# A change to a kernel

A Trainium2 kernel in raw Bass. Each change is traced through the code before it is run; then its result is given, and at the end why.

## The inputs

From the reference program:

~~~python
D_MODEL = 1024
BATCH = 1
SEQ = 512
DEPTH = 1
DEC_BATCH = 8
DEC_SEQ = 8
PAST_LEN = 4096
PAGE_SIZE = 128
D_MIX = D_MODEL
D_POOL = D_MIX // 2
D_CONV = D_MIX - D_POOL
POOL_WINDOWS = (2, 4, 8, 16)
N_POOL_GROUPS = len(POOL_WINDOWS)
POOL_GROUP = D_POOL // N_POOL_GROUPS
POOL_STATE = max(POOL_WINDOWS) - 1
CONV_HEADS = 8
CONV_HEAD_DIM = D_CONV // CONV_HEADS
CONV_W = 3
D_IN = D_POOL + 3 * D_CONV
N_EXPERT_GROUPS = 4
EXPERTS_PER_GROUP = 8
N_EXPERTS = N_EXPERT_GROUPS * EXPERTS_PER_GROUP
TOP_K_IN_GROUP = 2
D_EXPERT = D_MODEL // 2
DEEPNORM_ALPHA = (2.0 * DEPTH) ** 0.25
DEEPNORM_BETA = (8.0 * DEPTH) ** -0.25
LN_EPS = 1e-5
kernel_name = "hymba_pool_shortconv_hiermoe_step"
_drawn_inputs = setup_inputs
def setup_inputs(seed: int = 0) -> dict:
    key = jax.random.key(seed)
    ks = jax.random.split(key, 20)
    f32 = jnp.float32
    nrm = lambda k, shape, s: jax.random.normal(k, shape, f32) * s
    return {
        "x_prompt": nrm(ks[0], (BATCH, SEQ, D_MODEL), 1.0),
        "x_sample": nrm(ks[1], (DEC_BATCH, DEC_SEQ, D_MODEL), 1.0),
        "state_pool": nrm(ks[2], (DEC_BATCH, POOL_STATE, D_POOL), 1.0),
        "state_conv": nrm(ks[3], (DEC_BATCH, CONV_W - 1, D_CONV), 1.0),
        "w_in": nrm(ks[4], (D_MODEL, D_IN), D_MODEL ** -0.5),
        "w_pool_map": nrm(ks[5], (N_POOL_GROUPS, POOL_GROUP, POOL_GROUP), POOL_GROUP ** -0.5),
        "pool_scale": 1.0 + nrm(ks[6], (D_POOL,), 0.02),
        "conv_w": nrm(ks[7], (CONV_W, D_CONV), CONV_W ** -0.5),
        "w_out": nrm(ks[8], (D_MIX, D_MODEL), D_MIX ** -0.5 * DEEPNORM_BETA),
        "ln1_g": 1.0 + nrm(ks[9], (D_MODEL,), 0.02),
        "ln1_b": nrm(ks[10], (D_MODEL,), 0.02),
        "w_group": nrm(ks[11], (D_MODEL, N_EXPERT_GROUPS), D_MODEL ** -0.5),
        "b_group": nrm(ks[12], (N_EXPERT_GROUPS,), 0.01),
        "w_expert": nrm(ks[13], (D_MODEL, N_EXPERTS), D_MODEL ** -0.5),
        "b_expert": nrm(ks[14], (N_EXPERTS,), 0.01),
        "w1": nrm(ks[15], (N_EXPERTS, D_MODEL, D_EXPERT), D_MODEL ** -0.5),
        "w3": nrm(ks[16], (N_EXPERTS, D_MODEL, D_EXPERT), D_MODEL ** -0.5),
        "w2": nrm(ks[17], (N_EXPERTS, D_EXPERT, D_MODEL), D_EXPERT ** -0.5 * DEEPNORM_BETA),
        "ln2_g": 1.0 + nrm(ks[18], (D_MODEL,), 0.02),
        "ln2_b": nrm(ks[19], (D_MODEL,), 0.02),
    }
def setup_inputs(seed=0):
    import zlib
    import numpy as np
    out = dict(_drawn_inputs(seed))
    spreads = {}
    factors = {'pool_scale': 11.355, 'b_group': 8.0, 'b_expert': 22.51, 'ln2_g': 8.368, 'ln2_b': 8.213}
    for name, (base, spread) in spreads.items():
        noise = np.random.default_rng([zlib.crc32(name.encode()), seed]).standard_normal(out[name].shape)
        drawn = base * np.exp(spread * noise) if base else spread * noise
        out[name] = __import__('jax').numpy.asarray(drawn.astype(out[name].dtype))
    for name, factor in factors.items():
        out[name] = (out[name] * factor).astype(out[name].dtype)
    return out
~~~

## The kernel

This version passes the check below. Parts that the changes do not touch are left out, as marked.

~~~python
from contextlib import ExitStack
import concourse.bass as bass
from concourse import mybir
F32 = mybir.dt.float32
F32R = mybir.dt.float32r
BF16 = mybir.dt.bfloat16
I32 = mybir.dt.int32
ALU = mybir.AluOpType
ACT = mybir.ActivationFunctionType
AX = mybir.AxisListType
P = 128
D = 1024
KD = D // P
SEQ = 512
NB, NS = 8, 8
T = SEQ + NB * NS
HALF = T // 2
NT = 5
ROWS = [P, P, P, P, NB * NS]
DP = 512
NG = DP // P
HIST, CHIST = 15, 2
PV = HIST + SEQ
VEXT = PV + NB * (HIST + NS)
PU = CHIST + SEQ
UEXT = PU + NB * (CHIST + NS)
VTAIL = HIST * (1 + NB)
UTAIL = CHIST * (1 + NB)
EG, EPG = 4, 8
E = EG * EPG
NR = EG + E
F = 512
KF = F // P
SLOTS = 64
XTILES = (2 * T) // SLOTS
TILES = E + XTILES
NQ = (T - 1) // SLOTS
ALPHA = 2.0 ** 0.25
EPS = 1e-5
RING = 3
BLK = KD * F
FH = F // 2
DH = D // 2
KH = KD // 2
B1, B3, BY, BX, BXT, BHT = range(6)
def build(nc, x_prompt, x_sample, state_pool, state_conv, w_in, w_pool_map, pool_scale, conv_w, w_out,
          ln1_g, ln1_b, w_group, b_group, w_expert, b_expert, w1, w3, w2, ln2_g, ln2_b,
          y_prompt, y_sample, pool_prompt, conv_prompt, pool_sample, conv_sample):
    ctx = ExitStack()
    with ctx:
        def sb(name, shape, dt=F32):
            return ctx.enter_context(nc.sbuf_tensor(name, shape, dt))
        def sem(name):
            return ctx.enter_context(nc.semaphore(name))
        sums_dram = nc.dram_tensor("expert_sums", (T + SLOTS, D), F32).ap()
        x_tok = sb("x_tok", [P, NT, D])
        def parts(stack, name, *shape):
            return stack.enter_context(nc.sbuf_tensor(name, [P, *shape], F32R))
        with ExitStack() as early:
            xT = [parts(early, f"xT_{part}", KD, T) for part in ("high", "low")]
            w_part = [parts(early, f"w_in_{part}", 2, KD, P) for part in ("high", "low")]
            mix_high = parts(early, "mix_high", KD, T)
            parts(early, "untouched", 6 * BLK - 3 * KD * T - 4 * KD * P)
            wout_high0 = parts(early, "w_out_high0", KD, DP)
            wout_low = [parts(early, f"w_out_low{h}", KD, DP) for h in range(2)]
        with ExitStack() as early:
            wout_high1 = parts(early, "w_out_high1", KD, DP)
        wout_part = [[wout_high0, wout_low[0]], [wout_high1, wout_low[1]]]
        blocks = sb("blocks", [P, 9, BLK])
        with ExitStack() as early:
            mix_low = parts(early, "mix_low", KD, T)
        mix_part = [mix_high, mix_low]
        io = sb("io", [P, 6, D])
        equal = sb("equal", [P, 2 * NT, SLOTS])
        w_router = sb("w_router", [P, KD, NR])
        b_router = sb("b_router", [P, NR])
        ln1 = sb("ln1", [P, 2, D])
        ident = sb("ident", [P, P])
        before = sb("before", [P, P], BF16)
        ones = sb("ones", [P, P], BF16)
        iota = sb("iota", [P, SLOTS])
        rev = sb("rev", [P, EPG])
        edges = sb("edges", [P, NQ])
        tokval = sb("tokval", [P, NT])
        pad_row = sb("pad_row", [P, 1])
        chan = sb("chan", [P, NG, 4])
        w_map = sb("w_map", [P, NG, P])
        logits = sb("logits", [P, NT, NR])
        stats = sb("stats", [P, 2, 6])
        mv = sb("mv", [P, 2])
        rstd = sb("rstd", [P, NT, 2])
        std = sb("std", [P, 1])
        eps = sb("eps", [P, 2])
        gates = sb("gates", [P, NT, 2])
        rel = sb("rel", [P, 2 * NT])
        slot_row = sb("slot_row", [P, TILES], I32)
        slot_gate = sb("slot_gate", [P, TILES])
        scatter_idx = sb("scatter_idx", [P, 1], I32)
        extra = sb("extra", [1, XTILES + 1], I32)
        w1_slot = [blocks[:, b, :].rearrange("p (k f) -> p k f", k=KD) for b in (0, 3, 7)]
        w3_slot = [blocks[:, b, :].rearrange("p (k f) -> p k f", k=KD) for b in (1, 4, 8)]
        w2_slot = [blocks[:, b, :].rearrange("p (k d) -> p k d", k=KF) for b in (2, 5, 6)]
        ye = [io[:, u, :] for u in range(RING)]
        win_a = blocks[:, 7, :].rearrange("p (k c) -> p k c", k=KD)
        win_b = blocks[:, 8, :].rearrange("p (k c) -> p k c", k=KD)
        area = blocks[:, 5:7, :].rearrange("p a b -> p (a b)")
        at = 0
        vext = [area[:, at + i * VEXT:at + (i + 1) * VEXT] for i in range(2)]
        wsum = [area[:, at + (2 + i) * VEXT:at + (3 + i) * VEXT] for i in range(2)]
        pooled = area[:, at + 4 * VEXT:at + 4 * VEXT + T]
        io_flat = io[:, :, :].rearrange("p a b -> p (a b)")
        mixT = io_flat[:, 0:2 * NG * T].rearrange("p (j t) -> p j t", j=2 * NG)
        at = 2 * NG * T
# ... lines 114 to 126 left out
        at = 2 * NG * T
# ... lines 128 to 135 left out
            def take(*shape):
                n = 1
                for s in shape:
                    n *= s
                a = next(a for a in areas if a[0] + n <= a[1])
                a[0] += n
                v = io_flat[:, a[0] - n:a[0]]
                names = ["a", "b", "c", "d"][:len(shape)]
                if len(shape) > 1:
                    v = v.rearrange(f"p ({' '.join(names)}) -> p {' '.join(names)}",
                                    **dict(zip(names[1:], shape[1:])))
                return v
# ... lines 148 to 153 left out
        past_cnt = take(E, NQ)
# ... lines 155 to 162 left out
        pos, quot, base, expert, tile_no, col = [take(NT * 2) for _ in range(6)]
# ... lines 164 to 168 left out
        SHARED = 2
# ... lines 170 to 173 left out
        ps = ctx.enter_context(nc.psum_tensor("ps", [P, 8, 512], F32))
# ... lines 175 to 212 left out
        w2_loaded = [sem(f"w2_loaded{u}") for u in range(RING)]
        matched, rel_moved = sem("matched"), sem("rel_moved")
        loads_due = sem("loads_due")
        hot_ready = sem("hot_ready")
        fetched, xe_kept = sem("fetched"), sem("xe_kept")
        xe_turned, xeT_ready = sem("xe_turned"), sem("xeT_ready")
        h1_done = sem("h1_done")
        h_done, silu_ready, h_ready = sem("h_done"), sem("silu_ready"), sem("h_ready")
        h_turned, hT_ready = sem("h_turned"), sem("hT_ready")
        y_done, ylo_kept, yhi_kept = sem("y_done"), sem("ylo_kept"), sem("yhi_kept")
        index_ready, issued = sem("index_ready"), sem("issued")
        scattered = sem("scattered")
        ln2_loaded = sem("ln2_loaded")
        total_loaded = [sem(f"total_loaded{j}") for j in range(NT)]
        bias_ready, centred = sem("bias_ready"), sem("centred")
        gained = sem("gained")
        dve_out, pool_out = sem("dve_out"), sem("pool_out")
        out_stored = sem("out_stored")
        step = sem("step")
        block = ctx.enter_context(nc.Block())
        def wait(eng, semaphore, value):
            if not (isinstance(value, int) and value == 0):
                eng.wait_ge(semaphore, value)
        turn_banks = [4, 5, 0, 1, 2, 3, 4, 5, 2, 3]
        def token_rows(tensor_prompt, tensor_sample, j):
            if j < NT - 1:
                return tensor_prompt[0, j * P:(j + 1) * P, :]
            return tensor_sample.rearrange("b s d -> (b s) d")
        @block.sync
        def _(sp):
            win = w_in.rearrange("(p k) c -> p k c", k=KD)
            wout = w_out.rearrange("(j p) d -> p j d", p=P)
            def load_x(j):
                sp.dma_start(x_tok[0:ROWS[j], j, :], token_rows(x_prompt, x_sample, j)).then_inc(x_loaded[j], 16)
            def load_values(c):
                sp.dma_start(win_a[:, :, c * P:(c + 1) * P], win[:, :, c * P:(c + 1) * P]).then_inc(value_loaded[c], 16)
# ... lines 249 to 268 left out
            def load_w1(u, e):
                load_in(w1_slot[u], w1, e, w1_loaded[u])
            def load_w3(u, e):
                load_in(w3_slot[u], w3, e, w3_loaded[u])
            def load_in(slot, w, e, loaded):
                src = w[e] if isinstance(e, int) else w[bass.DynSlice(e, 1)].rearrange("e d f -> (e d) f")
                sp.dma_start(slot.rearrange("p (g c) f -> p g c f", g=2),
                             src.rearrange("(g p c) f -> p g c f", g=2, c=KH)).then_inc(loaded, 16)
            def load_w2(u, e):
                sp.dma_start(w2_slot[u], expert_w2(e)).then_inc(w2_loaded[u], 16)
            def expert_w2(e):
                src = w2[e] if isinstance(e, int) else w2[bass.DynSlice(e, 1)].rearrange("e f d -> (e f) d")
                return src.rearrange("(k p) d -> p k d", p=P)
# ... lines 282 to 304 left out
            def load_tile(u, n, seq):
# ... lines 306 to 316 left out
                load_w3(u, seq)
                sp.wait_ge(y_done, seq - 2)
                sp.sem_inc(loads_due, 1)
                sp.wait_ge(w1_loaded[u], own)
# ... lines 321 to 329 left out
            with sp.If(n_extra > 0):
                sp.wait_ge(y_done, E - 2)
                e = sp.value_load(extra[0:1, 0:1], min_val=0, max_val=E - 1)
                load_w1(2, e)
                load_w3(2, e)
                load_w2(2, e)
            with sp.If(n_extra > 1):
                with sp.Fori(1, n_extra) as v:
                    sp.wait_ge(y_done, v + E)
                    e = sp.value_load(extra[0:1, bass.DynSlice(v, 1)], min_val=0, max_val=E - 1)
                    load_w1(2, e)
                    load_w3(2, e)
                    load_w2(2, e)
            sp.wait_ge(y_done, E - 1)
            sp.dma_start(ln2[:, 0, :], ln2_g.partition_broadcast(P)).then_inc(ln2_loaded, 16)
            sp.dma_start(ln2[:, 1, :], ln2_b.partition_broadcast(P)).then_inc(ln2_loaded, 16)
            sp.wait_ge(scattered, n_extra * 16 + 16 * E)
            for j in range(NT):
                r = ROWS[j]
                sp.dma_start(total[0:r, j], sums_dram[j * P:j * P + r]).then_inc(total_loaded[j], 16)
            for j in (0, 2, 1, 3, 4):
                if j < SHARED:
# ... lines 352 to 357 left out
        def _(pe):
            x_view = x_tok[:, :, :].rearrange("p j (q k) -> p j k q", k=KD)
            pe.wait_ge(consts_made, 1)
            def turn_x(j):
                r = ROWS[j]
                pe.wait_ge(x_loaded[j], 16)
                for h in range(2):
                    if j >= 3:
                        pe.wait_ge(xT_low, (2, 6)[j - 3] + h - 1)
                    b = turn_banks[(2 * j + h) ]
                    for i in range(4):
                        mm = pe.transpose(ps[:, b, i * r:(i + 1) * r], x_view[0:r, j, 4 * h + i, :], ident[0:r, 0:r])
                    mm.then_inc(x_turned, 1)
            for j in range(4):
                turn_x(j)
            def turn_rows():
                pe.wait_ge(rows_loaded, 80)
                for g in range(NG):
                    mm = pe.transpose(ps[:, 6, g * 120:(g + 1) * 120], pool_rows[0:120, g * P:(g + 1) * P],
                                      ident[0:120, 0:120])
                mm.then_inc(rows_turned, 1)
                for g in range(NG):
                    pe.transpose(ps[:, 7, g * 4:(g + 1) * 4], chan_rows[0:4, g * P:(g + 1) * P], ident[0:4, 0:4])
                    mm = pe.transpose(ps[:, 7, 16 + g * 16:32 + g * 16], conv_rows[0:16, g * P:(g + 1) * P],
                                      ident[0:16, 0:16])
                mm.then_inc(rows_turned, 1)
# ... lines 384 to 401 left out
            def pool_map(g):
                pe.wait_ge(pooled_ready, g + 1)
                if g:
                    pe.wait_ge(map_kept, g)
                else:
                    pe.wait_ge(rows_kept, 2)
                for h in range(2):
                    mm = pe.matmul(ps[:, 6 + h, 0:HALF], w_map[:, g, :], pooled[:, h * HALF:(h + 1) * HALF],
                                   start=True, stop=True)
                mm.then_inc(map_done, 1)
            def turn_tail(tail, n):
                for g in range(NG):
                    pe.transpose(ps[0:n, 4, g * P:(g + 1) * P], tail[:, g, 0:n], ident[:, :])
                    mm = pe.transpose(ps[0:NB * n, 5, g * P:(g + 1) * P], tail[:, g, n:n + NB * n], ident[:, :])
                mm.then_inc(tail_turned, 1)
# ... lines 417 to 453 left out
            def turn_x1(j):
                r = ROWS[j]
                pe.wait_ge(x1_ready, j + 1)
                if j:
                    pe.wait_ge(x1T_ready, 2 * j)
                else:
                    pe.wait_ge(tail_kept, 2)
                for k in range(KD):
                    mm = pe.transpose(ps[:, 4 + k // 4, (k % 4) * r:(k % 4 + 1) * r], x_view[0:r, j, k, :],
                                      ident[0:r, 0:r])
                    if k % 4 == 3:
                        mm.then_inc(x1_turned, 1)
            def route(j):
                r = ROWS[j]
                pe.wait_ge(x1T_ready, 2 * j + 2)
                if j >= 2:
                    pe.wait_ge(logits_kept, j - 1)
                for k in range(KD):
                    mm = pe.matmul(ps[0:r, 6 + j % 2, 0:NR], x1T[:, k, 0:r], w_router[:, k, :],
                                   start=(k == 0), stop=(k == KD - 1))
                mm.then_inc(logits_done, 1)
# ... lines 475 to 490 left out
            def keep_warm(products):
                for _ in range(products):
                    pe.matmul(ps[:, 0, 0:P], ident[:, :], ident[:, :], start=True, stop=True)
# ... lines 494 to 502 left out
            mm.then_inc(count_done, 1)
            def fetch(seq, i, before_last=None):
                pe.wait_ge(hot_ready, seq + 1)
                for j in range(NT):
                    if before_last and j == NT - 1:
                        before_last()
                    for g in range(2):
                        mm = pe.matmul(ps[64 * g:64 * g + 64, BX, :], hot[i][:, j, :], x_tok[:, j, g * DH:(g + 1) * DH],
                                       start=(j == 0), stop=(j == NT - 1))
                mm.then_inc(fetched, 1)
            def turn_tile(seq):
                pe.wait_ge(xe_kept, seq + 1)
                v = xe.rearrange("p (q c) -> p c q", c=KH)
                for c in range(KH):
                    mm = pe.transpose(ps[:, BXT, c * P:(c + 1) * P], v[:, c, :], ident[:, :])
                mm.then_inc(xe_turned, 1)
            def hidden(u, n, seq, in_between=None):
                pe.wait_ge(xeT_ready, seq + 1)
                for w, loaded, done, b in ((w1_slot[u], w1_loaded[u], h1_done, B1), (w3_slot[u], w3_loaded[u], h_done, B3)):
                    pe.wait_ge(loaded, n * 16 + 16)
                    for k in range(KD):
                        x = xeT[:, k % KH, k // KH * SLOTS:(k // KH + 1) * SLOTS]
                        for g in range(2):
                            mm = pe.matmul(ps[64 * g:64 * g + 64, b, 0:FH], x, w[:, k, g * FH:(g + 1) * FH],
                                           start=(k == 0), stop=(k == KD - 1))
                    mm.then_inc(done, 1)
                    if in_between and done is h1_done:
                        in_between()
            def turn_hidden(seq):
                pe.wait_ge(h_ready, seq + 1)
                for c in range(2):
                    mm = pe.transpose(ps[:, BHT, c * P:(c + 1) * P], h_rows[:, c * P:(c + 1) * P], ident[:, :])
                mm.then_inc(h_turned, 1)
            def down(u, n, seq, halfway=None):
                pe.wait_ge(w2_loaded[u], n * 16 + 16)
                wait(pe, ylo_kept, seq)
                wait(pe, yhi_kept, seq)
                pe.wait_ge(hT_ready, seq + 1)
                for k in range(KF):
                    if halfway and k == KF // 2:
                        halfway()
                    for g in range(2):
                        mm = pe.matmul(ps[64 * g:64 * g + 64, BY, :], hT[:, k % 2, k // 2 * SLOTS:(k // 2 + 1) * SLOTS],
                                       w2_slot[u][:, k, g * DH:(g + 1) * DH], start=(k == 0), stop=(k == KF - 1))
                mm.then_inc(y_done, 1)
            def tile(u, n, seq, following, in_between=None):
                hidden(u, n, seq, in_between)
                if following is None:
                    turn_hidden(seq)
                    down(u, n, seq)
                else:
                    fetch(seq + 1, following, lambda: turn_hidden(seq))
                    down(u, n, seq, lambda: turn_tile(seq + 1))
            def token_table():
                pe.wait_ge(table_rhs_ready, 1)
                for a in range(2 * NT):
                    for g in range(2):
                        mm = pe.matmul(ps[64 * g:64 * g + 64, 7, 0:2 * TILES], hot_col[:, a, :],
                                       slot_val[:, a, :, :].rearrange("p b c -> p (b c)"), start=(a == 0),
                                       stop=(a == 2 * NT - 1))
                mm.then_inc(table_done, 1)
# ... lines 564 to 582 left out
        def _(act):
            def copy(out, in_, **kw):
                return nc.scalar.activation(out, in_, ACT.Copy, **kw)
            def high_of_x(i):
                j, h = i // 2, i % 2
                r = ROWS[j]
                act.wait_ge(x_turned, i + 1)
                copy(xT[0][:, 4 * h:4 * h + 4, j * P:j * P + r],
                     ps[:, turn_banks[i], 0:4 * r].rearrange("p (k t) -> p k t", k=4)).then_inc(xT_high, 1)
            def high_of_w(c):
                part, g = c // NG, c % NG
                if part == 0:
                    act.wait_ge(value_loaded[g], 16)
                elif g == 0:
                    act.wait_ge(win_loaded[part - 1], 16)
                if c >= 2:
                    act.wait_ge(in_done, c - 1)
                copy(w_part[0][:, c % 2, :, :], (win_a, win_b)[part % 2][:, :, g * P:(g + 1) * P]).then_inc(w_high, 1)
            for i in range(6):
                high_of_x(i)
# ... lines 603 to 606 left out
            def keep_values(g):
                act.wait_ge(in_done, g + 1)
                if g >= 2:
                    act.wait_ge(pooled_ready, g - 1)
                    act.wait_ge(vtail_kept, g - 1)
                b = 2 * (g % 2)
                v = vext[g % 2]
                copy(v[:, HIST:HIST + HALF], ps[:, b, 0:HALF])
                copy(v[:, HIST + HALF:PV], ps[:, b + 1, 0:SEQ - HALF])
                copy(v[:, PV:VEXT].rearrange("p (b t) -> p b t", b=NB)[:, :, HIST:],
                     ps[:, b + 1, SEQ - HALF:HALF].rearrange("p (b t) -> p b t", b=NB)).then_inc(in_act, 1)
            def keep_map(g):
                act.wait_ge(map_done, g + 1)
                nc.scalar.activation(mixT[:, g, 0:HALF], ps[:, 6, 0:HALF], ACT.Identity, scale=chan[:, g, 3:4])
                nc.scalar.activation(mixT[:, g, HALF:T], ps[:, 7, 0:HALF], ACT.Identity,
                                     scale=chan[:, g, 3:4]).then_inc(map_kept, 1)
            def keep_c(g):
                act.wait_ge(in_done, NG + g + 1)
                b = 2 * (g % 2)
                copy(mixT[:, NG + g, 0:HALF], ps[:, b, 0:HALF])
                copy(mixT[:, NG + g, HALF:T], ps[:, b + 1, 0:HALF]).then_inc(in_act, 1)
            keep_values(0)
            high_of_w(2)
# ... lines 630 to 645 left out
            copy(wsum[0][0:HIST, 0:DP], ps[0:HIST, 4, :])
            copy(wsum[1][0:NB * HIST, 0:DP], ps[0:NB * HIST, 5, :]).then_inc(tail_kept, 1)
            act.wait_ge(tail_kept, 1)
            act.dma_start(pool_prompt[0], wsum[0][0:HIST, 0:DP]).then_inc(tail_stored, 16)
# ... lines 650 to 653 left out
            def high_of_mix(k):
                if k < NG:
                    act.wait_ge(map_kept, k + 1)
                else:
                    act.wait_ge(in_dve, k + 1)
                copy(mix_high[:, k, :], mixT[:, k, :]).then_inc(mix_is_high, 1)
            def high_of_wout(h):
                act.wait_ge(wout_loaded[h], 16)
                if h:
                    act.wait_ge(in_done, 16)
                copy(wout_part[h][0][:, :, :], (win_a, win_b)[h]).then_inc(wout_is_high, 1)
            for k in range(NG):
                high_of_mix(k)
# ... lines 667 to 675 left out
            copy(pooled[0:CHIST, 0:DP], ps[0:CHIST, 4, :])
            copy(equal_flat[0:NB * CHIST, 0:DP], ps[0:NB * CHIST, 5, :]).then_inc(tail_kept, 1)
            act.wait_ge(tail_kept, 2)
            act.dma_start(conv_prompt[0], pooled[0:CHIST, 0:DP]).then_inc(tail_stored, 16)
# ... lines 680 to 682 left out
            def keep_x1T(j):
                r = ROWS[j]
                for h in range(2):
                    act.wait_ge(x1_turned, 2 * j + h + 1)
                    if j:
                        act.wait_ge(logits_done, j)
                    copy(x1T[:, 4 * h:4 * h + 4, 0:r],
                         ps[:, 4 + h, 0:4 * r].rearrange("p (k t) -> p k t", k=4)).then_inc(x1T_ready, 1)
            def deviation(n, r, eps_):
                act.wait_ge(var_ready, n + 1)
                nc.scalar.activation(std[0:r, :], mv[0:r, 1:2], ACT.Sqrt, bias=eps_[0:r, :]).then_inc(std_ready, 1)
# ... lines 694 to 696 left out
            for j in range(NT):
                if j + 1 < NT:
                    deviation(j + 1, ROWS[j + 1], eps[:, 0:1])
                act.wait_ge(x1_ready, j + 1)
                act.dma_start(sums_dram[j * P:(j + 1) * P, :], x_tok[:, j, :]).then_inc(x1_stored, 16)
                keep_x1T(j)
            act.wait_ge(diff_ready, 1)
# ... lines 704 to 706 left out
            def silu_of(seq):
                act.wait_ge(h1_done, seq + 1)
                nc.scalar.activation(silu, ps[:, B1, 0:FH], ACT.Silu).then_inc(silu_ready, 1)
            def keep_xe(seq):
                act.wait_ge(fetched, seq + 1)
                copy(xe, ps[:, BX, :]).then_inc(xe_kept, 1)
            def keep_xeT(seq):
                act.wait_ge(xe_turned, seq + 1)
                copy(xeT, ps[:, BXT, :].rearrange("p (c s) -> p c s", c=KH)).then_inc(xeT_ready, 1)
            def keep_y(u, seq, left):
                wait(act, scattered, left * 16)
                act.wait_ge(y_done, seq + 1)
                copy(ye[u][0:SLOTS, 0:DH], ps[0:SLOTS, BY, :]).then_inc(ylo_kept, 1)
            def tile(u, seq, left):
                silu_of(seq)
                keep_xe(seq + 1)
                keep_xeT(seq + 1)
                keep_y(u, seq, left)
            keep_xe(0)
            keep_xeT(0)
            for seq in range(RING):
                tile(seq, seq, 0)
            with act.Fori(1, E // RING) as n:
                for u in range(RING):
                    tile(u, n * RING + u, n * RING + (u - 2))
            tile(0, E - 2, E - 4)
            silu_of(E - 1)
            keep_y(1, E - 1, E - 3)
            act.wait_ge(extra_ready, 1)
            n_extra = act.value_load(extra[0:1, XTILES:XTILES + 1], min_val=0, max_val=XTILES)
# ... lines 737 to 750 left out
        def _(pool):
            g = nc.gpsimd
            g.memset(ident[:, :], 0.0).then_inc(fills_made, 1)
            g.memset(before[:, :], 1.0).then_inc(fills_made, 1)
            pool.wait_ge(fills_made, 2)
            g.affine_select(out=ident[:, :], in_=ident[:, :], compare_op=ALU.not_equal, fill=1.0, base=0,
                            pattern=[[-1, P]], channel_multiplier=1).then_inc(consts_made, 1)
            g.affine_select(out=before[:, :], in_=before[:, :], compare_op=ALU.is_gt, fill=0.0, base=0,
                            pattern=[[1, P]], channel_multiplier=-1)
            for i in range(2):
                g.memset(vext[i][:, 0:HIST], 0.0)
            g.iota(counts, [[1, HIST]], base=1, channel_multiplier=0,
                   allow_small_or_imprecise_dtypes=True).then_inc(fills_made, 1)
            g.memset(ones[:, :], 1.0)
            g.memset(eps[:, 0:1], EPS)
            g.memset(eps[:, 1:2], EPS / ALPHA ** 2)
            g.memset(logits[:, NT - 1, :], 0.0)
            g.iota(iota[:, :], [[1, SLOTS]], base=0, channel_multiplier=0, allow_small_or_imprecise_dtypes=True)
            g.iota(rev[:, :], [[-1, EPG]], base=EPG, channel_multiplier=0, allow_small_or_imprecise_dtypes=True)
            g.iota(edges[:, :], [[SLOTS, NQ]], base=SLOTS, channel_multiplier=0, allow_small_or_imprecise_dtypes=True)
            g.iota(pad_row[:, :], [[0, 1]], base=T + 1, channel_multiplier=1, allow_small_or_imprecise_dtypes=True)
            g.iota(tokval[:, :], [[P, NT]], base=1, channel_multiplier=1,
                   allow_small_or_imprecise_dtypes=True).then_inc(fills_made, 1)
            pool.wait_ge(fills_made, 4)
            g.memset(tokval[64:P, NT - 1:NT], 0.0).then_inc(consts_made, 1)
            pool.wait_ge(consts_made, 2)
            for c in range(NG):
                v = vext[c % 2]
                pool.wait_ge(in_act, c + 1)
                g.tensor_copy(vtail[:, c, 0:HIST], v[:, PV - HIST:PV])
                pool.wait_ge(pooled_ready, c + 1)
                g.tensor_copy(vtail[:, c, HIST:VTAIL].rearrange("p (b t) -> p b t", b=NB),
                              v[:, PV:VEXT].rearrange("p (b t) -> p b t", b=NB)[:, :, NS:]).then_inc(vtail_kept, 1)
            for c in range(NG):
                pool.wait_ge(in_dve, c + 1)
                v = vext[c % 2]
                g.tensor_copy(utail[:, c, 0:CHIST], v[:, PU - CHIST:PU])
                g.tensor_copy(utail[:, c, CHIST:UTAIL].rearrange("p (b t) -> p b t", b=NB),
                              v[:, PU:UEXT].rearrange("p (b t) -> p b t", b=NB)[:, :, NS:]).then_inc(utail_kept, 1)
            def add_outputs(u, seq):
                wait(pool, scattered, seq * 16)
                g.tensor_copy(scatter_idx[0:SLOTS, :],
                              slot_row[0:SLOTS, bass.DynSlice(seq, 1)]).then_inc(index_ready, 1)
                pool.wait_ge(index_ready, seq + 1)
                pool.wait_ge(ylo_kept, seq + 1)
                pool.wait_ge(yhi_kept, seq + 1)
                pool.sem_inc(issued, 1)
                g.indirect_dma_start(out=sums_dram[:, :],
                                     out_offset=bass.IndirectOffsetOnAxis(ap=scatter_idx[0:SLOTS, 0:1], axis=0),
                                     in_=ye[u][0:SLOTS, :], in_offset=None, bounds_check=last_row,
                                     oob_is_err=True, compute_op=ALU.add).then_inc(scattered, 16)
            last_row = pool.to_reg(T + SLOTS - 1)
            pool.wait_ge(table_ready, 1)
            pool.wait_ge(x1_stored, 16 * NT)
            for seq in range(RING):
                add_outputs(seq, seq)
            with pool.Fori(1, E // RING) as n:
                for u in range(RING):
                    add_outputs(u, n * RING + u)
            add_outputs(0, E - 2)
            add_outputs(1, E - 1)
            pool.wait_ge(extra_ready, 1)
            n_extra = pool.value_load(extra[0:1, XTILES:XTILES + 1], min_val=0, max_val=XTILES)
            with pool.If(n_extra > 0):
                with pool.Fori(0, n_extra) as v:
                    add_outputs(2, v + E)
            pool.wait_ge(ln2_loaded, 32)
            for j in range(SHARED):
                row = normed[0:ROWS[j], j, :]
                pool.wait_ge(centred, j + 1)
                g.tensor_tensor(row, row, ln2[0:ROWS[j], 0, :], ALU.mult).then_inc(gained, 1)
                pool.wait_ge(gained, j + 1)
                g.tensor_tensor(row, row, ln2[0:ROWS[j], 1, :], ALU.add).then_inc(pool_out, 1)
        @block.vector
        def _(dve):
# ... lines 826 to 828 left out
            def settled(ins):
                steps[0] += 1
                ins.then_inc(step, 1)
                dve.wait_ge(step, steps[0])
            v.memset(x_tok[ROWS[NT - 1]:P, NT - 1, :], 0.0).then_inc(tile_padded, 1)
            def low_of_x(i):
                j, h = i // 2, i % 2
                r = ROWS[j]
                high, low = [x[:, 4 * h:4 * h + 4, j * P:j * P + r] for x in xT]
                dve.wait_ge(xT_high, i + 1)
                v.tensor_tensor(low, ps[:, turn_banks[i], 0:4 * r].rearrange("p (k t) -> p k t", k=4), high,
                                ALU.subtract).then_inc(xT_low, 1)
            def low_of_w(c):
                high, low = [w[:, c % 2, :, :] for w in w_part]
                g = c % NG
                dve.wait_ge(w_high, c + 1)
                v.tensor_tensor(low, (win_a, win_b)[c // NG % 2][:, :, g * P:(g + 1) * P], high,
                                ALU.subtract).then_inc(w_low, 1)
# ... lines 847 to 885 left out
            def low_of_mix(k):
                dve.wait_ge(mix_is_high, k + 1)
                v.tensor_tensor(mix_low[:, k, :], mixT[:, k, :], mix_high[:, k, :], ALU.subtract).then_inc(mix_is_low, 1)
            def low_of_wout(h):
                dve.wait_ge(wout_is_high, h + 1)
                v.tensor_tensor(wout_part[h][1][:, :, :], (win_a, win_b)[h], wout_part[h][0][:, :, :],
                                ALU.subtract).then_inc(wout_is_low, 1)
# ... lines 893 to 931 left out
            def residual(h, j):
                o, r = h * NT + j, ROWS[j]
                dve.wait_ge(out_done, o + 1)
                x = x_tok[0:r, j, h * 512:(h + 1) * 512]
                return v.scalar_tensor_tensor(x, x, ALPHA, ps[0:r, o % 4, :], ALU.mult, ALU.add)
            def deviation_of(row, r):
                v.bn_stats(stats[0:r, 0, :], row[:, 0:512])
                settled(v.bn_stats(stats[0:r, 1, :], row[:, 512:D]))
                settled(v.bn_aggr(mv[0:r, :], stats[0:r, :, :].rearrange("p a b -> p (a b)")))
                dve.sem_inc(var_ready, 1)
            def scale_of(r, scale):
                deviations[0] += 1
                dve.wait_ge(std_ready, deviations[0])
                settled(v.reciprocal(scale, std[0:r, :]))
            def norm1(j):
                r = ROWS[j]
                settled(residual(1, j))
                dve.sem_inc(out_kept, 1)
                row = x_tok[0:r, j, :]
                deviation_of(row, r)
                v.scalar_tensor_tensor(row, row, mv[0:r, 0:1], ln1[0:r, 0, :], ALU.subtract, ALU.mult)
                scale_of(r, rstd[0:r, j, 0:1])
                v.scalar_tensor_tensor(row, row, rstd[0:r, j, 0:1], ln1[0:r, 1, :], ALU.mult,
                                       ALU.add).then_inc(x1_ready, 1)
            def keep_logits(j):
                r = ROWS[j]
                dve.wait_ge(logits_done, j + 1)
                v.tensor_tensor(logits[0:r, j, :], ps[0:r, 6 + j % 2, 0:NR], b_router[0:r, :], ALU.add).then_inc(logits_kept, 1)
            for j in range(NT):
                residual(0, j).then_inc(out_kept, 1)
            dve.wait_ge(ln1_loaded, 32)
            dve.wait_ge(router_loaded, 64)
            dve.wait_ge(consts_made, 2)
            for j in range(4):
                norm1(j)
            keep_logits(0)
            keep_logits(1)
            norm1(4)
            for j in range(2, NT):
                keep_logits(j)
            dve.wait_ge(logits_kept, NT)
            def choose(n_, src, largest, hot, tmp):
                wide = [P, NT, n_]
                settled(v.tensor_reduce(largest, src, AX.X, ALU.max))
                settled(v.tensor_tensor(tmp, src, largest.unsqueeze(2).to_broadcast(wide), ALU.is_equal))
                settled(v.tensor_tensor(tmp, tmp, rev[:, 0:n_].unsqueeze(1).to_broadcast(wide), ALU.mult))
                settled(v.tensor_reduce(best, tmp, AX.X, ALU.max))
                settled(v.tensor_tensor(hot, tmp, best.unsqueeze(2).to_broadcast(wide), ALU.is_equal))
            lg = logits[:, :, 0:EG]
            le = logits[:, :, EG:NR].rearrange("p n (g e) -> p n g e", g=EG)
# ... lines 982 to 1000 left out
            A = 2 * NT
            def row(x, n):
                return x.unsqueeze(1).to_broadcast([P, n, x.shape[-1]])
# ... lines 1004 to 1013 left out
            def match_slots(seq, used):
                wait(dve, fetched, used)
                wait(dve, hot_ready, seq)
                wait(dve, rel_moved, seq)
                v.tensor_tensor(equal[:, :, :], iota[:, :].unsqueeze(1).to_broadcast([P, A, SLOTS]),
                                rel[:, :].unsqueeze(2).to_broadcast([P, A, SLOTS]), ALU.is_equal).then_inc(matched, 1)
            def sum_choices(seq, i):
                dve.wait_ge(matched, seq + 1)
                both = equal[:, :, :].rearrange("p (n k) c -> p n k c", k=2)
                v.tensor_tensor(hot[i], both[:, :, 0, :], both[:, :, 1, :], ALU.add).then_inc(hot_ready, 1)
            def move_rel(seq):
                dve.wait_ge(matched, seq + 1)
                v.tensor_scalar(rel[:, :], rel[:, :], -float(SLOTS), None, ALU.add).then_inc(rel_moved, 1)
            def make_hot(seq, i, used):
                match_slots(seq, used)
                move_rel(seq)
                sum_choices(seq, i)
# ... lines 1031 to 1056 left out
            settled(v.scalar_tensor_tensor(rel[:, :], tile_no, float(SLOTS), col, ALU.mult, ALU.add))
            v.tensor_scalar(rel[:, :], rel[:, :], -2.0 * SLOTS, None, ALU.add).then_inc(rel_moved, 1)
            v.tensor_tensor(hot_col, row(iota[:, :], A), col.unsqueeze(2).to_broadcast([P, A, SLOTS]), ALU.is_equal)
            settled(v.tensor_tensor(hot_tile, row(iota[:, 0:TILES], A),
# ... lines 1061 to 1063 left out
            for k in range(2):
                v.tensor_tensor(val5[:, :, k, 0, :], hot4[:, :, k, :],
                                tokval[:, :].unsqueeze(2).to_broadcast([P, NT, TILES]), ALU.mult)
                last = v.tensor_tensor(val5[:, :, k, 1, :], hot4[:, :, k, :],
                                       gates[:, :, k].unsqueeze(2).to_broadcast([P, NT, TILES]), ALU.mult)
            last.then_inc(table_rhs_ready, 1)
            settled(v.tensor_tensor(over[0:1], upto[0:1].unsqueeze(1).to_broadcast([1, XTILES, E]),
                                    iota[0:1, 0:XTILES].unsqueeze(2).to_broadcast([1, XTILES, E]), ALU.is_le))
            settled(v.tensor_reduce(over_n[0:1], over[0:1], AX.X, ALU.add))
            v.tensor_scalar(extra[0:1, 0:XTILES], over_n[0:1], float(E - 1), None, ALU.min)
            v.tensor_copy(extra[0:1, XTILES:XTILES + 1], upto[0:1, E - 1:E]).then_inc(extra_ready, 1)
            dve.wait_ge(table_done, 1)
            token = ps[0:SLOTS, 7, 0:TILES]
            empty = past_cnt.rearrange("p e q -> p (e q)")[0:SLOTS, 0:TILES]
            v.tensor_copy(slot_gate[:, :], ps[:, 7, TILES:2 * TILES])
            settled(v.tensor_scalar(empty, token, 0.0, pad_row[0:SLOTS, :], ALU.is_equal, ALU.mult))
            settled(v.scalar_tensor_tensor(slot_row[0:SLOTS, :], token, -1.0, empty, ALU.add, ALU.add))
            dve.sem_inc(table_ready, 1)
            def products(seq):
                dve.wait_ge(silu_ready, seq + 1)
                dve.wait_ge(h_done, seq + 1)
                v.scalar_tensor_tensor(h_rows, silu, slot_gate[:, bass.DynSlice(seq, 1)], ps[:, B3, 0:FH],
                                       ALU.mult, ALU.mult).then_inc(h_ready, 1)
            def keep_hT(seq):
                dve.wait_ge(h_turned, seq + 1)
                v.tensor_copy(hT, ps[:, BHT, 0:2 * P].rearrange("p (c s) -> p c s", c=2)).then_inc(hT_ready, 1)
            def keep_y(u, seq, left):
                wait(dve, scattered, left * 16)
                dve.wait_ge(y_done, seq + 1)
                v.tensor_copy(ye[u][0:SLOTS, DH:D], ps[64:64 + SLOTS, BY, :]).then_inc(yhi_kept, 1)
            def tile(u, seq, left, hot_too=True):
                products(seq)
                if hot_too:
                    make_hot(seq + 2, (u + 2) % RING, seq)
                keep_hT(seq)
                keep_y(u, seq, left)
            for seq in range(RING):
                tile(seq, seq, 0)
            with dve.Fori(1, E // RING) as n:
                for u in range(RING):
                    tile(u, n * RING + u, n * RING + (u - 2))
            tile(0, E - 2, E - 4)
            tile(1, E - 1, E - 3, False)
            n_extra = dve.value_load(extra[0:1, XTILES:XTILES + 1], min_val=0, max_val=XTILES)
            with dve.If(n_extra > 0):
                with dve.Fori(0, n_extra) as i:
                    tile(2, i + E, i + E, False)
                    make_hot(i + E + 1, 2, i + E + 1)
            for j in range(NT):
                r, row_j = ROWS[j], total[0:ROWS[j], j, :]
                scale, bias = rstd[0:r, j, 0:1], rstd[0:r, j, 1:2]
                dve.wait_ge(total_loaded[j], 16)
                deviation_of(row_j, r)
                if j < SHARED:
                    scale_of(r, scale)
                    v.scalar_tensor_tensor(bias, mv[0:r, 0:1], -1.0, scale, ALU.mult, ALU.mult).then_inc(bias_ready, 1)
# ... lines 1120 to 1126 left out
_INS = ["x_prompt", "x_sample", "state_pool", "state_conv", "w_in", "w_pool_map", "pool_scale", "conv_w", "w_out",
        "ln1_g", "ln1_b", "w_group", "b_group", "w_expert", "b_expert", "w1", "w3", "w2", "ln2_g", "ln2_b"]
_OUTS = [(1, SEQ, D), (NB, NS, D), (1, HIST, DP), (1, CHIST, DP), (NB, HIST, DP), (NB, CHIST, DP)]
def kernel(**inputs):
# ... lines 1131 to 1135 left out
    for name in _INS:
        a = np.ascontiguousarray(inputs[name])
        arrays[f"in_{name}"] = a
        args.append(nc.dram_tensor(f"in_{name}", a.shape, mybir.dt.from_np(a.dtype), kind="ExternalInput").ap())
    for i, shape in enumerate(_OUTS):
        args.append(nc.dram_tensor(f"out_{i}", shape, F32, kind="ExternalOutput").ap())
# ... lines 1142 to 1145 left out
~~~

## The check

Each version is built for the chip and then run in the instruction-level simulator with its race detector on. The run must end, and the outputs must be finite and agree with the reference within bounds. A version can fail by a data race, a semaphore race, a deadlock, NaN or inf, wrong values, a read of memory that it has not written, or a refusal by the build. The simulator fills memory that was never written with NaN and refuses most reads of bytes that still belong to an earlier tile. The race detector takes semaphore waits and drains, with what follows from them, as order. Queue order serves between TensorE's matmuls and transposes, except in the row-tile case below; on another engine it does not order a compute instruction's write after an earlier compute instruction's read, whatever the distance. It also counts as data races, when nothing orders them, two engines on one PSUM bank and 32-partition quadrant, reads included; two matmuls from different row tiles of one tiling mode into one bank and quadrant; and two Pool instructions in which different Q7 cores both read or both write the same 16 partitions, the cores being counted from each operand's start partition. A wait on an engine's compute instruction covers its earlier compute instructions. Most reads of SBUF or PSUM bytes last written under another tensor's name are refused, padding included.

## Change 1, to the kernel above

~~~diff
--- before.py
+++ after.py
@@ -53,6 +53,7 @@
         def sem(name):
             return ctx.enter_context(nc.semaphore(name))
         sums_dram = nc.dram_tensor("expert_sums", (T + SLOTS, D), F32).ap()
+        half_rows = sums_dram.rearrange("t (g d) -> (t g) d", g=2)
         x_tok = sb("x_tok", [P, NT, D])
         def parts(stack, name, *shape):
             return stack.enter_context(nc.sbuf_tensor(name, [P, *shape], F32R))
@@ -83,6 +84,7 @@
         edges = sb("edges", [P, NQ])
         tokval = sb("tokval", [P, NT])
         pad_row = sb("pad_row", [P, 1])
+        half_of = sb("half_of", [P, 1])
         chan = sb("chan", [P, NG, 4])
         w_map = sb("w_map", [P, NG, P])
         logits = sb("logits", [P, NT, NR])
@@ -100,7 +102,7 @@
         w1_slot = [blocks[:, b, :].rearrange("p (k f) -> p k f", k=KD) for b in (0, 3, 7)]
         w3_slot = [blocks[:, b, :].rearrange("p (k f) -> p k f", k=KD) for b in (1, 4, 8)]
         w2_slot = [blocks[:, b, :].rearrange("p (k d) -> p k d", k=KF) for b in (2, 5, 6)]
-        ye = [io[:, u, :] for u in range(RING)]
+        ye = [io[:, u, 0:DH] for u in range(RING)]
         win_a = blocks[:, 7, :].rearrange("p (k c) -> p k c", k=KD)
         win_b = blocks[:, 8, :].rearrange("p (k c) -> p k c", k=KD)
         area = blocks[:, 5:7, :].rearrange("p a b -> p (a b)")
@@ -219,7 +221,7 @@
         h1_done = sem("h1_done")
         h_done, silu_ready, h_ready = sem("h_done"), sem("silu_ready"), sem("h_ready")
         h_turned, hT_ready = sem("h_turned"), sem("hT_ready")
-        y_done, ylo_kept, yhi_kept = sem("y_done"), sem("ylo_kept"), sem("yhi_kept")
+        y_done, y_kept = sem("y_done"), sem("y_kept")
         index_ready, issued = sem("index_ready"), sem("issued")
         scattered = sem("scattered")
         ln2_loaded = sem("ln2_loaded")
@@ -535,8 +537,7 @@
                 mm.then_inc(h_turned, 1)
             def down(u, n, seq, halfway=None):
                 pe.wait_ge(w2_loaded[u], n * 16 + 16)
-                wait(pe, ylo_kept, seq)
-                wait(pe, yhi_kept, seq)
+                wait(pe, y_kept, seq)
                 pe.wait_ge(hT_ready, seq + 1)
                 for k in range(KF):
                     if halfway and k == KF // 2:
@@ -716,7 +717,7 @@
             def keep_y(u, seq, left):
                 wait(act, scattered, left * 16)
                 act.wait_ge(y_done, seq + 1)
-                copy(ye[u][0:SLOTS, 0:DH], ps[0:SLOTS, BY, :]).then_inc(ylo_kept, 1)
+                copy(ye[u], ps[:, BY, :]).then_inc(y_kept, 1)
             def tile(u, seq, left):
                 silu_of(seq)
                 keep_xe(seq + 1)
@@ -768,7 +769,10 @@
             g.iota(iota[:, :], [[1, SLOTS]], base=0, channel_multiplier=0, allow_small_or_imprecise_dtypes=True)
             g.iota(rev[:, :], [[-1, EPG]], base=EPG, channel_multiplier=0, allow_small_or_imprecise_dtypes=True)
             g.iota(edges[:, :], [[SLOTS, NQ]], base=SLOTS, channel_multiplier=0, allow_small_or_imprecise_dtypes=True)
-            g.iota(pad_row[:, :], [[0, 1]], base=T + 1, channel_multiplier=1, allow_small_or_imprecise_dtypes=True)
+            for h in range(2):
+                g.iota(pad_row[64 * h:64 * h + 64, :], [[0, 1]], base=T + 1, channel_multiplier=1,
+                       allow_small_or_imprecise_dtypes=True)
+                g.memset(half_of[64 * h:64 * h + 64, :], float(h))
             g.iota(tokval[:, :], [[P, NT]], base=1, channel_multiplier=1,
                    allow_small_or_imprecise_dtypes=True).then_inc(fills_made, 1)
             pool.wait_ge(fills_made, 4)
@@ -789,17 +793,15 @@
                               v[:, PU:UEXT].rearrange("p (b t) -> p b t", b=NB)[:, :, NS:]).then_inc(utail_kept, 1)
             def add_outputs(u, seq):
                 wait(pool, scattered, seq * 16)
-                g.tensor_copy(scatter_idx[0:SLOTS, :],
-                              slot_row[0:SLOTS, bass.DynSlice(seq, 1)]).then_inc(index_ready, 1)
+                g.tensor_copy(scatter_idx[:, :], slot_row[:, bass.DynSlice(seq, 1)]).then_inc(index_ready, 1)
                 pool.wait_ge(index_ready, seq + 1)
-                pool.wait_ge(ylo_kept, seq + 1)
-                pool.wait_ge(yhi_kept, seq + 1)
+                pool.wait_ge(y_kept, seq + 1)
                 pool.sem_inc(issued, 1)
-                g.indirect_dma_start(out=sums_dram[:, :],
-                                     out_offset=bass.IndirectOffsetOnAxis(ap=scatter_idx[0:SLOTS, 0:1], axis=0),
-                                     in_=ye[u][0:SLOTS, :], in_offset=None, bounds_check=last_row,
+                g.indirect_dma_start(out=half_rows[:, :],
+                                     out_offset=bass.IndirectOffsetOnAxis(ap=scatter_idx[:, 0:1], axis=0),
+                                     in_=ye[u], in_offset=None, bounds_check=last_row,
                                      oob_is_err=True, compute_op=ALU.add).then_inc(scattered, 16)
-            last_row = pool.to_reg(T + SLOTS - 1)
+            last_row = pool.to_reg(2 * (T + SLOTS) - 1)
             pool.wait_ge(table_ready, 1)
             pool.wait_ge(x1_stored, 16 * NT)
             for seq in range(RING):
@@ -1073,11 +1075,12 @@
             v.tensor_scalar(extra[0:1, 0:XTILES], over_n[0:1], float(E - 1), None, ALU.min)
             v.tensor_copy(extra[0:1, XTILES:XTILES + 1], upto[0:1, E - 1:E]).then_inc(extra_ready, 1)
             dve.wait_ge(table_done, 1)
-            token = ps[0:SLOTS, 7, 0:TILES]
-            empty = past_cnt.rearrange("p e q -> p (e q)")[0:SLOTS, 0:TILES]
+            token = ps[:, 7, 0:TILES]
+            empty = past_cnt.rearrange("p e q -> p (e q)")[:, 0:TILES]
             v.tensor_copy(slot_gate[:, :], ps[:, 7, TILES:2 * TILES])
-            settled(v.tensor_scalar(empty, token, 0.0, pad_row[0:SLOTS, :], ALU.is_equal, ALU.mult))
-            settled(v.scalar_tensor_tensor(slot_row[0:SLOTS, :], token, -1.0, empty, ALU.add, ALU.add))
+            settled(v.tensor_scalar(empty, token, 0.0, pad_row[:, :], ALU.is_equal, ALU.mult))
+            settled(v.scalar_tensor_tensor(empty, token, -1.0, empty, ALU.add, ALU.add))
+            settled(v.tensor_scalar(slot_row[:, :], empty, 2.0, half_of[:, :], ALU.mult, ALU.add))
             dve.sem_inc(table_ready, 1)
             def products(seq):
                 dve.wait_ge(silu_ready, seq + 1)
@@ -1087,27 +1090,22 @@
             def keep_hT(seq):
                 dve.wait_ge(h_turned, seq + 1)
                 v.tensor_copy(hT, ps[:, BHT, 0:2 * P].rearrange("p (c s) -> p c s", c=2)).then_inc(hT_ready, 1)
-            def keep_y(u, seq, left):
-                wait(dve, scattered, left * 16)
-                dve.wait_ge(y_done, seq + 1)
-                v.tensor_copy(ye[u][0:SLOTS, DH:D], ps[64:64 + SLOTS, BY, :]).then_inc(yhi_kept, 1)
-            def tile(u, seq, left, hot_too=True):
+            def tile(u, seq, hot_too=True):
                 products(seq)
                 if hot_too:
                     make_hot(seq + 2, (u + 2) % RING, seq)
                 keep_hT(seq)
-                keep_y(u, seq, left)
             for seq in range(RING):
-                tile(seq, seq, 0)
+                tile(seq, seq)
             with dve.Fori(1, E // RING) as n:
                 for u in range(RING):
-                    tile(u, n * RING + u, n * RING + (u - 2))
-            tile(0, E - 2, E - 4)
-            tile(1, E - 1, E - 3, False)
+                    tile(u, n * RING + u)
+            tile(0, E - 2)
+            tile(1, E - 1, False)
             n_extra = dve.value_load(extra[0:1, XTILES:XTILES + 1], min_val=0, max_val=XTILES)
             with dve.If(n_extra > 0):
                 with dve.Fori(0, n_extra) as i:
-                    tile(2, i + E, i + E, False)
+                    tile(2, i + E, False)
                     make_hot(i + E + 1, 2, i + E + 1)
             for j in range(NT):
                 r, row_j = ROWS[j], total[0:ROWS[j], j, :]
~~~

### Trace

1. The hunks, in order.
- `half_rows`: a view of `sums_dram` as [2·(T+SLOTS), DH] = [1280, 512].
- `half_of`: a new SBUF tensor [P, 1], fp32.
- `ye[u]` becomes `io[:, u, 0:DH]`, [128, 512].
- `ylo_kept` and `yhi_kept` merge into `y_kept`.
- PE `down`: one wait, `wait(pe, y_kept, seq)`.
- ACT `keep_y`: copies all of `ps[:, BY, :]` into `ye[u]`, increments `y_kept`.
- Pool: `pad_row` is filled by two 64-partition iotas, `half_of` by two memsets.
- Pool `add_outputs`: 128 indices, 128 rows of 512, into `half_rows`; `last_row` = 1279.
- DVE table: `token`, `empty`, `pad_row` cover 128 partitions; a third instruction writes `slot_row`.
- DVE `keep_y` is removed with its waits on `scattered` and `y_done`.

2. Layout. `down` writes `ps[64 * g:64 * g + 64, BY, :]` from `w2_slot[u][:, k, g * DH:(g + 1) * DH]`, so partition 64g+s holds half g of slot s. Row t·2+g of `half_rows` is `sums_dram[t, g*512:(g+1)*512]`. The index needed is 2·row+g, and `slot_row = empty * 2.0 + half_of` with `half_of` = h on partitions 64h to 64h+63 gives it.

3. Are partitions 64 to 127 of `token` written? `token_table` writes `ps[64 * g:64 * g + 64, 7, 0:2 * TILES]` for both g from the same `hot_col` and `slot_val`, so both halves hold the same table. TILES = 32 + 1152 // 64 = 50, so columns 0:50 lie inside the written 0:100. `dve.wait_ge(table_done, 1)` comes before the read.

4. Index values. Each iota has `base=T + 1`, `channel_multiplier=1`. The Trainium skill does not say whether the channel counts from the operand's start partition. Counted from the start, `pad_row` = 577+s on both halves. An empty slot gives 0 − 1 + 577 + s = 576+s, index 1152+2s+g, largest 2·639+1 = 1279 = `last_row`. Token 1 gives indices 0 and 1; token 576 gives 1150 and 1151. All are exact in fp32. Counted absolutely, partition 127 would give 2·703+1 = 1407, beyond the bound with `oob_is_err=True`. This stays open as a secondary risk. The Trainium skill, DMA: Bandwidth & Descriptors, requires unique indices within one scatter; the factor 2 and `half_of` keep the two halves apart, and pad rows differ by s.

5. Are the pad rows written? `act.dma_start(sums_dram[j * P:(j + 1) * P, :], x_tok[:, j, :])` for j = 0 to 4 covers rows 0 to 639, and `pool.wait_ge(x1_stored, 16 * NT)` precedes the first scatter.

6. `empty` is a [128, 50] piece of `past_cnt`, whose row holds E·NQ = 32·8 = 256 elements. The first instruction writes it on all partitions, the second rewrites it in place, the third reads it; each is `settled`. The instructions take one tensor from PSUM at most, and the SBUF operands start at partition 0. Earlier users of `past_cnt` are left out; the instruction that first overwrites it stands at the same place in the DVE stream as before.

7. Order of `half_of` and `pad_row` before the DVE reads. The writes precede the `tokval` iota that raises `fills_made` to 4; `pool.wait_ge(fills_made, 4)` precedes the memset that raises `consts_made` to 2; `dve.wait_ge(consts_made, 2)` follows. A wait on an engine's compute instruction covers its earlier compute instructions, so the chain holds.

8. The new Pool instructions among themselves. They are: iota on `pad_row[0:64]`, memset on `half_of[0:64]`, iota on `pad_row[64:128]`, memset on `half_of[64:128]`, with no wait between them. The Trainium skill, GPSIMD Engine Reference, states that consecutive Pool instructions are no barrier between the Q7 cores. The check counts a race where different cores both write the same 16 partitions, cores counted from the operand's start partition. The iota on `pad_row[64:128]` has core 0 on partitions 64 to 79, core 3 on 112 to 127. The neighbours `g.iota(edges[:, :], ...)` before it and `g.iota(tokval[:, :], ...)` after it start at partition 0, so core 4 writes 64 to 79 and core 7 writes 112 to 127. Is there a wait between? The last one before is `pool.wait_ge(fills_made, 2)`; the next is `pool.wait_ge(fills_made, 4)`, after the `tokval` iota. Nothing orders them.

9. Does the rule need shared bytes? As worded it names the same 16 partitions, not the same bytes. The passing code has one printed Pool write from partition 64, `g.memset(tokval[64:P, NT - 1:NT], 0.0)`. It is fenced on both sides: `pool.wait_ge(fills_made, 4)` before, and `.then_inc(consts_made, 1)` with `pool.wait_ge(consts_made, 2)` after. The first wait is explained by the overlap with the `tokval` iota. The second is not: the Pool instructions that follow write `vtail` and never touch `tokval`. It orders a start-64 write against later start-0 writes to other tensors, which is the pair found in step 8. The new start-64 iota and memset have neither fence.

10. Semaphore counts. `y_kept` rises once per tile on ACT. seq 0: `down` skips the wait, ACT waits `y_done` ≥ 1, Pool waits `y_kept` ≥ 1. seq 4 (n = 1, u = 1): PE waits `y_kept` ≥ 4, so the copy of tile 3 has left bank BY; ACT waits `scattered` ≥ 2·16, the scatter of tile 1 that last read `ye[1]`. seq 31: `keep_y(1, E - 1, E - 3)` waits 29·16, covering tile 28. ACT's extra tiles are left out. ACT is now the only reader of BY, and `y_done` orders it after the PE write.

11. The removed DVE waits. `y_done` ≥ seq+1 implied that `down(seq)` had read `hT` before `keep_hT(seq + 1)`. That copy waits `h_turned` ≥ seq+2, raised by a transpose issued after `down(seq)`; queue order serves between TensorE instructions, which closes it. `h_rows` is rewritten after `h_done` ≥ seq+2, later than `turn_hidden(seq)`. `hot` keeps `wait(dve, fetched, used)`. The wait on `scattered` guarded only `ye`, which DVE no longer writes. The final section waits `total_loaded[j]`, which follows `scattered` = n_extra·16 + 16·E on SP. No other instruction waited on `yhi_kept` in the printed lines, so no cycle forms.

12. `scatter_idx[:, :]` is rewritten after `wait(pool, scattered, seq * 16)`, which covers the previous scatter's index read and its accumulate; source and destination both start at partition 0. `half_of` adds a few bytes per partition, too little to sum.

13. Weighing. Layout, bounds, counts and the removed waits close. The unfenced Pool writes from partition 64 meet the stated Q7-core rule against the start-0 iotas beside them, on every schedule, during constant setup, before any scatter. The doubt is whether the detector applies the rule across different tensors; step 9 suggests it does. The iota channel question of step 4 would be met much later. The forecast is a data race on the Pool engine.

Verdict before the run: it fails with a data race (chance of passing: 30 in 100).

### Result

The version failed with a data race.

~~~text
RaceCondition: Serialization hazard (Pool instruction with Q7 core 4 writing SBUF partitions 64-79 then Pool instruction with Q7 core 0 writing SBUF partitions 64-79): the earlier instruction is Pool instruction #19 and engine Pool is only synchronized with Pool instructions through #6 when the current instruction issues; two Q7 cores both reading, or both writing, the same 16 SBUF partitions at the same time can corrupt data and hang the Pool engine (seen on trn2 hardware). Make the Pool engine wait for the earlier instruction's completion before it issues the current one.
Earlier instruction:
I-2618 :  PL Iota out=[dt.float32@edges_set:[[8, 128], [1, 8]]] pattern=[[64, 8]] base=64 channel_multiplier=0 
Current instruction:
I-2621 :  PL Iota out=[dt.float32@pad_row_set+64:[[1, 64], [1, 1]]] pattern=[[0, 1]] base=577 channel_multiplier=1 
~~~

## Trying a fix

Step 8 found it: message instruction I-2618 is the `edges` iota, core 4 writing partitions 64-79; I-2621 is the iota at `pad_row[64:128]`, core 0 there. The start-64 writes need fences on both sides; the place of the `tokval` memset already has them.

~~~diff
--- before.py
+++ after.py
@@ -770,11 +770,11 @@
             g.iota(rev[:, :], [[-1, EPG]], base=EPG, channel_multiplier=0, allow_small_or_imprecise_dtypes=True)
             g.iota(edges[:, :], [[SLOTS, NQ]], base=SLOTS, channel_multiplier=0, allow_small_or_imprecise_dtypes=True)
-            for h in range(2):
-                g.iota(pad_row[64 * h:64 * h + 64, :], [[0, 1]], base=T + 1, channel_multiplier=1,
-                       allow_small_or_imprecise_dtypes=True)
-                g.memset(half_of[64 * h:64 * h + 64, :], float(h))
+            g.iota(pad_row[0:64, :], [[0, 1]], base=T + 1, channel_multiplier=1, allow_small_or_imprecise_dtypes=True)
+            g.memset(half_of[0:64, :], 0.0)
             g.iota(tokval[:, :], [[P, NT]], base=1, channel_multiplier=1,
                    allow_small_or_imprecise_dtypes=True).then_inc(fills_made, 1)
             pool.wait_ge(fills_made, 4)
+            g.iota(pad_row[64:P, :], [[0, 1]], base=T + 1, channel_multiplier=1, allow_small_or_imprecise_dtypes=True)
+            g.memset(half_of[64:P, :], 1.0)
             g.memset(tokval[64:P, NT - 1:NT], 0.0).then_inc(consts_made, 1)
             pool.wait_ge(consts_made, 2)
~~~

`fills_made` at 4 completes every start-0 write before the group. Its three writes all start at 64, so their cores agree. `consts_made` at 2 then covers them for Pool and, through its existing wait, for DVE. No count or space changes. The open risks are the iota's channel base at partition 64, which could break the index bound, and a later fault in the wider scatter or in left-out lines. Both seem smaller than the closed fault. Chance of passing: 83 in 100.

The patched version passed the check.

The run confirms that both fences order the start-64 fills and that nothing behind the first fault fails this check; the patched version was not run on a chip. The patch cures the fault: it moves two fills between waits already there, adds no wait and gives up no part of the change. The forecast's risk of the iota's channel base did not come true.

## Why change 1 failed

The deciding rule is the check's, and the message repeats it: two Pool instructions in which different Q7 cores both write, or both read, the same 16 partitions need a wait or an explicit drain between them, whichever tensors they touch. Here both write. The Trainium skill, GPSIMD Engine Reference, says consecutive Pool instructions are no barrier between cores. The message reports corruption and hangs seen on trn2; no chip run is shown. Before the change, `pad_row` was filled by one start-0 iota, whose cores matched its neighbours'.

The trace in hindsight. Step 8 decided it. Step 9 inferred from the `tokval` fences that shared bytes are not needed; the message confirms it, with two tensors. Step 4's channel question is settled for the simulator: the patched version keeps an iota starting at 64. At least 32·64 − 1152 = 896 slots of the first 32 tiles are empty, and an absolute count would give each an index of at least 2·640 + 1 = 1281 in the upper half, beyond 1279. The patched version keeps the layout, bounds and waits of steps 2, 3, 5 and 10 to 12, which the simulator accepted. Steps 6 and 10 rested partly on left-out lines: earlier users of `past_cnt` and ACT's extra tiles.

To carry over. When a change adds a Pool instruction or moves an operand's start partition, count the Q7 cores from each operand's start. Wherever an earlier or later Pool instruction puts a different core on the same 16 partitions, both writing or both reading, check for a wait or an explicit drain between the two, even when they touch different tensors.
